# Expert 0's gate/up bias matmuls issued ahead of the routing wait, and the PE warm-up matmuls moved to another PSUM bank

A Trainium2 kernel in raw Bass, reviewed for correctness before it was run.

## The reference

~~~python
import math
import jax, jax.numpy as jnp
from jax import lax
import numpy as np
D_MODEL = 1024
BATCH = 1
SEQ = 256
DEPTH = 1
D_MIX = D_MODEL
ATT_HEADS = 8
HEAD_DIM = 64
D_ATT = ATT_HEADS * HEAD_DIM
CONV_GROUPS = 8
D_CONV = D_MIX - D_ATT
CONV_WIDTH = 31
Q_BLOCK = 128
N_EXPERTS = 32
TOP_K = 4
D_FF = 1024
SWIGLU_LIMIT = 7.0
SWIGLU_ALPHA = 1.702
RMS_EPS = 1e-6
LN_EPS = 1e-5
MASK_VALUE = -1e30
D_IN = 3 * D_ATT + ATT_HEADS + 2 * D_CONV
kernel_name = "hybrid_fox_conformer_moe_layer"
def rmsnorm(x, g):
    xf = x.astype(jnp.float32)
    y = xf * lax.rsqrt(jnp.mean(xf * xf, axis=-1, keepdims=True) + RMS_EPS)
    return (y * g.astype(jnp.float32)).astype(x.dtype)
def layernorm(x, g, b):
    xf = x.astype(jnp.float32)
    mu = jnp.mean(xf, axis=-1, keepdims=True)
    var = jnp.mean(jnp.square(xf - mu), axis=-1, keepdims=True)
    y = (xf - mu) * lax.rsqrt(var + LN_EPS)
    return (y * g.astype(jnp.float32) + b.astype(jnp.float32)).astype(x.dtype)
def forgetting_attention(q, k, v, log_f):
    B, H, T, Dh = q.shape
    scale = 1.0 / math.sqrt(Dh)
    c = lax.cumsum(log_f, axis=2)
    k_pos = jnp.arange(T)
    n_blocks = T // Q_BLOCK
    def one_block(i):
        start = i * Q_BLOCK
        q_blk = lax.dynamic_slice_in_dim(q, start, Q_BLOCK, axis=2)
        c_blk = lax.dynamic_slice_in_dim(c, start, Q_BLOCK, axis=2)
        s = jnp.einsum('bhqd,bhkd->bhqk', q_blk, k).astype(jnp.float32) * scale
        s = s + c_blk[..., :, None] - c[..., None, :]
        q_pos = start + jnp.arange(Q_BLOCK)
        causal = k_pos[None, :] <= q_pos[:, None]
        s = jnp.where(causal, s, MASK_VALUE)
        p = jax.nn.softmax(s, axis=-1).astype(v.dtype)
        return jnp.einsum('bhqk,bhkd->bhqd', p, v)
    o = lax.map(one_block, jnp.arange(n_blocks))
    o = jnp.transpose(o, (1, 0, 3, 2, 4))
    return o.reshape(B, T, H * Dh)
def conformer_conv(glu_in, w_dw, b_dw, ln_g, ln_b):
    a, g = jnp.split(glu_in, 2, axis=-1)
    u = a * jax.nn.sigmoid(g)
    y = lax.conv_general_dilated(
        u, w_dw[:, None, :], window_strides=(1,),
        padding=[(CONV_WIDTH - 1, 0)],
        dimension_numbers=('NWC', 'WIO', 'NWC'),
        feature_group_count=D_CONV) + b_dw
    y = layernorm(y, ln_g, ln_b)
    return jax.nn.silu(y)
def moe_ffn(x, w_router, b_router, w_gu, b_gu, w_down, b_down):
    logits = (x @ w_router + b_router).astype(jnp.float32)
    top_vals, top_idx = lax.top_k(logits, TOP_K)
    top_w = jax.nn.softmax(top_vals, axis=-1)
    gates = jnp.sum(jax.nn.one_hot(top_idx, N_EXPERTS, dtype=jnp.float32)
                    * top_w[..., None], axis=1).astype(x.dtype)
    def expert(acc, params):
        wgu_e, bgu_e, wd_e, bd_e, gate_e = params
        h = x @ wgu_e + bgu_e
        hg, hu = h[:, :D_FF], h[:, D_FF:]
        hg = jnp.minimum(hg, SWIGLU_LIMIT)
        hu = jnp.clip(hu, -SWIGLU_LIMIT, SWIGLU_LIMIT)
        act = (hu + 1.0) * (hg * jax.nn.sigmoid(SWIGLU_ALPHA * hg))
        y = act @ wd_e + bd_e
        return acc + gate_e[:, None] * y, None
    acc0 = jnp.zeros_like(x)
    out, _ = lax.scan(expert, acc0, (w_gu, b_gu, w_down, b_down, gates.T))
    return out
def setup_inputs(seed: int = 0) -> dict:
    key = jax.random.key(seed)
    ks = jax.random.split(key, 20)
    f32 = jnp.float32
    nrm = lambda k, shape, s: jax.random.normal(k, shape, f32) * s
    return {
        "x": nrm(ks[0], (BATCH, SEQ, D_MODEL), 1.0),
        "norm_mix_g": 1.0 + nrm(ks[1], (D_MODEL,), 0.02),
        "w_in": nrm(ks[2], (D_MODEL, D_IN), D_MODEL ** -0.5),
        "b_f": jax.random.uniform(ks[3], (ATT_HEADS,), f32, 1.0, 5.0),
        "b_glu": nrm(ks[4], (2 * D_CONV,), 0.02),
        "w_dw": nrm(ks[5], (CONV_WIDTH, D_CONV), CONV_WIDTH ** -0.5),
        "b_dw": nrm(ks[6], (D_CONV,), 0.02),
        "ln_g": 1.0 + nrm(ks[7], (D_CONV,), 0.02),
        "ln_b": nrm(ks[8], (D_CONV,), 0.02),
        "w_out": nrm(ks[9], (D_MIX, D_MODEL), D_MIX ** -0.5),
        "norm_ffn_g": 1.0 + nrm(ks[10], (D_MODEL,), 0.02),
        "w_router": nrm(ks[11], (D_MODEL, N_EXPERTS), D_MODEL ** -0.5),
        "b_router": nrm(ks[12], (N_EXPERTS,), 0.01),
        "w_gu": nrm(ks[13], (N_EXPERTS, D_MODEL, 2 * D_FF), D_MODEL ** -0.5),
        "b_gu": nrm(ks[14], (N_EXPERTS, 2 * D_FF), 0.02),
        "w_down": nrm(ks[15], (N_EXPERTS, D_FF, D_MODEL), D_FF ** -0.5),
        "b_down": nrm(ks[16], (N_EXPERTS, D_MODEL), 0.02),
        "norm_final_g": 1.0 + nrm(ks[17], (D_MODEL,), 0.02),
    }
def reference(x, norm_mix_g, w_in, b_f, b_glu, w_dw, b_dw, ln_g, ln_b, w_out,
              norm_ffn_g, w_router, b_router, w_gu, b_gu, w_down, b_down,
              norm_final_g):
    B, T, D = x.shape
    h = x
    for _ in range(DEPTH):
        xn = rmsnorm(h, norm_mix_g)
        proj = xn @ w_in
        o0 = 0
        q = proj[..., o0:o0 + D_ATT]; o0 += D_ATT
        k = proj[..., o0:o0 + D_ATT]; o0 += D_ATT
        v = proj[..., o0:o0 + D_ATT]; o0 += D_ATT
        f_logit = proj[..., o0:o0 + ATT_HEADS]; o0 += ATT_HEADS
        glu_in = proj[..., o0:o0 + 2 * D_CONV] + b_glu
        heads = lambda t: jnp.transpose(t.reshape(B, T, ATT_HEADS, HEAD_DIM), (0, 2, 1, 3))
        log_f = jax.nn.log_sigmoid((f_logit + b_f).astype(jnp.float32))
        log_f = jnp.transpose(log_f, (0, 2, 1))
        att_o = forgetting_attention(heads(q), heads(k), heads(v), log_f)
        conv_o = conformer_conv(glu_in, w_dw, b_dw, ln_g, ln_b)
        mixed = jnp.concatenate([att_o, conv_o], axis=-1)
        h = h + mixed @ w_out
        hn = rmsnorm(h, norm_ffn_g).reshape(B * T, D)
        h = h + moe_ffn(hn, w_router, b_router, w_gu, b_gu, w_down, b_down).reshape(B, T, D)
    return rmsnorm(h, norm_final_g)
_drawn_inputs = setup_inputs
def setup_inputs(seed=0):
    import zlib
    import numpy as np
    out = dict(_drawn_inputs(seed))
    spreads = {}
    factors = {'b_gu': 5.555, 'b_down': 6.379, 'norm_final_g': 2.869}
    for name, (base, spread) in spreads.items():
        noise = np.random.default_rng([zlib.crc32(name.encode()), seed]).standard_normal(out[name].shape)
        drawn = base * np.exp(spread * noise) if base else spread * noise
        out[name] = __import__('jax').numpy.asarray(drawn.astype(out[name].dtype))
    for name, factor in factors.items():
        out[name] = (out[name] * factor).astype(out[name].dtype)
    return out
~~~

## The kernel before

This version passed the check below.

Parts that the change does not touch are left out, as marked.

~~~python
from contextlib import ExitStack
import concourse.bass as bass
import numpy as np
from concourse import mybir
F32 = mybir.dt.float32
BF16 = mybir.dt.bfloat16
I32 = mybir.dt.int32
U32 = mybir.dt.uint32
ALU = mybir.AluOpType
ACT = mybir.ActivationFunctionType
AX = mybir.AxisListType
P = 128
TOP_K = 4
Q_BLOCK = 128
SWIGLU_LIMIT = 7.0
SWIGLU_ALPHA = 1.702
RMS_EPS = 1e-6
LN_EPS = 1e-5
MASK_VALUE = -1e30
SENTINEL = 3e38
SLOTS = 11
SLOT = 4096
UNIT = 2048
BLOCK = 512
CAP = 64
def hybrid_layer(nc, x, norm_mix_g, w_in, b_f, b_glu, w_dw, b_dw, ln_g, ln_b, w_out, norm_ffn_g,
                 w_router, b_router, w_gu, b_gu, w_down, b_down, norm_final_g, out):
    _, SEQ, D = x.shape
    HEADS = b_f.shape[0]
    D_CONV = b_dw.shape[0]
    D_ATT = D - D_CONV
    DH = D_ATT // HEADS
    TAPS = w_dw.shape[0]
    E = w_router.shape[1]
    D_FF = w_down.shape[1]
    TB = SEQ // P
    KB = D // P
    CB = D_CONV // P
    FB = D_FF // P
    HALF = D // 2
    PAD = TAPS - 1
    SCALE = float(DH) ** -0.5
    assert SEQ == 2 * P == 2 * Q_BLOCK and D == D_FF == 1024 and D_ATT == D_CONV == HALF == 512
    assert DH == 64 and SEQ % CAP == 0 and E <= P
    PIECES = ["glu_a", "glu_g", "q", "k", "v", "out_conv", "out_att"]
    PIECE_COLS = {"q": 0, "k": D_ATT, "v": 2 * D_ATT,
                  "glu_a": 3 * D_ATT + HEADS, "glu_g": 3 * D_ATT + HEADS + D_CONV}
    F_COL = 3 * D_ATT
    PIECE_SLOT = {"glu_a": 2, "glu_g": 3, "q": 4, "k": 5, "v": 6, "out_conv": 9, "out_att": 10}
    UP_CHUNKS, DOWN_CHUNKS = KB // 2, FB // 4
    CHUNKS = UP_CHUNKS + DOWN_CHUNKS
    PAIRS = E // 2
# ... lines 53 to 58 left out
    GROUPS = [(0, [0, 1, 2, 3]), (0, [4, 5, 6, 7])] + [(1, [h, h + 1]) for h in range(0, HEADS, 2)]
    with ExitStack() as ctx:
        def sb(name, shape, dt):
            return ctx.enter_context(nc.sbuf_tensor(name, shape, dt))
        def sem(name):
            return ctx.enter_context(nc.semaphore(name))
# ... lines 65 to 86 left out
        ROWS_SLOT, CONV_SLOT, KEYS_SLOT = 1, 7, 8
# ... lines 88 to 107 left out
        GAIN_SLOT = (CHUNKS * E + CHUNKS) % SLOTS
        final_gain = ring[:, GAIN_SLOT * SLOT:GAIN_SLOT * SLOT + D]
        bgu_rows = sb("bgu_rows", [P, HALF], F32)
        extra_sel = sb("extra_sel", [P, 2, 2, CAP], F32)
        ident = sb("ident", [P, P], F32)
        ident_b = sb("ident_b", [P, P], BF16)
        causal = sb("causal", [P, P], BF16)
# ... lines 115 to 120 left out
        G_MIX, B_A, B_G, B_DW, LN_G, LN_B, G_FFN = 0, 8, 12, 16, 20, 24, 28
# ... lines 122 to 139 left out
        over_all = sb("over_all", [1, 1], I32)
        select = sb("select", [P, TB, CAP], BF16)
        weighted = sb("weighted", [P, TB, 2 * CAP], F32)
        resid = ctx.enter_context(nc.psum_tensor("resid", [P, TB, D], F32))
        work = ctx.enter_context(nc.psum_tensor("work", [P, 4, 512], F32))
        GATE_BANK, UP_BANK, TURN_BANK, OUT_BANK = range(4)
        S_BANKS, T_BANK, O_BANK = (2, 3, 1, 2, 1, 2), 3, 0
        x_in = [sem(f"x_in{t}") for t in range(TB)]
        vecs_in, dw_in, wf_in, bf_in = sem("vecs_in"), sem("dw_in"), sem("wf_in"), sem("bf_in")
        bgu_in, router_in, final_gain_in = sem("bgu_in"), sem("router_in"), sem("final_gain_in")
        bdown_in, decay_in, result_out = sem("bdown_in"), sem("decay_in"), sem("result_out")
        glu_in = [{name: sem(f"{name}_in{half}") for name in PIECES[:2]} for half in range(2)]
# ... lines 152 to 180 left out
        FIRST = 2
        OPS = TAPS - FIRST + 2
        BANK_OF = {n: (n - 1) % 4 for n in range(1, 10)} | {10: 1, 11: 0}
        LN_BANK = 2
        HALVES = 2 * TB
        HT_BANKS = ((1, 2), (0, 1))
        LOGITS_BANKS = (3, 2)
# ... lines 188 to 198 left out
        def extras(eng, one, total):
            with eng.If(total > 0):
                with eng.Fori(0, E) as e:
                    more = eng.value_load(over[0:1, 0, bass.ds(e, 1)], min_val=0, max_val=1)
                    before = eng.value_load(over[0:1, 1, bass.ds(e, 1)], min_val=0, max_val=E)
                    with eng.If(more > 0):
                        with eng.Fori(0, SEQ // CAP - 1) as r:
                            one(e, r + 1, before * (SEQ // CAP - 1) + r)
        block = ctx.enter_context(nc.Block())
        @block.sync
        def _(sp):
# ... lines 210 to 222 left out
            for name in PIECES[2:]:
# ... lines 224 to 230 left out
                if name == "q":
                    sp.dma_start(bgu_rows[:, :], b_gu.rearrange("e (r n) -> (e r) n", n=HALF)).then_inc(bgu_in, 16)
            released = {ROWS_SLOT: ((vecs_turned, 1), (taps_turned, 1)),
                        PIECE_SLOT["glu_a"]: ((proj_done, 5),), PIECE_SLOT["glu_g"]: ((proj_done, 5),), PIECE_SLOT["q"]: ((proj_done, 7),),
# ... lines 235 to 278 left out
        def _(pool):
            nc.gpsimd.memset(ident[:, :], 0.0).then_inc(ident_step, 1)
            pool.wait_ge(ident_step, 1)
            nc.gpsimd.affine_select(out=ident[:, :], in_=ident[:, :], compare_op=ALU.not_equal, fill=1.0,
                                    base=0, pattern=[[-1, P]], channel_multiplier=1).then_inc(ident_ready, 1)
            nc.gpsimd.memset(wf_sb[:, :, :], 0.0).then_inc(wf_zeroed, 1)
# ... lines 285 to 323 left out
        def _(act):
# ... lines 325 to 329 left out
            act.wait_ge(ident_ready, 1)
            nc.scalar.activation(stat[:, 15:16], ident[:, 0:1], ACT.Sqrt)
            for t in range(TB):
                act.wait_ge(x_in[t], 16)
# ... lines 334 to 346 left out
            act.wait_ge(bf_in, 16)
            nc.scalar.activation(fg[:, 0, :], work[0:HEADS, 0, 0:SEQ], ACT.Identity, bias=bf_col[:, :]).then_inc(proj_copied, 1)
            act.wait_ge(fg_step, 1)
            nc.scalar.activation(fg[:, 2, :], fg[:, 1, :], ACT.Exp).then_inc(decay_exp, 1)
# ... lines 351 to 354 left out
            for c in range(CB):
                act.wait_ge(proj_done, 2 + c)
                nc.scalar.activation(conv_y[:, c, :], work[:, (1 + c) % 4, SEQ:2 * SEQ], ACT.Sigmoid,
                                     bias=cols[:, B_G + c:B_G + c + 1])
                nc.scalar.activation(u_pad[:, c, PAD:PAD + SEQ], work[:, (1 + c) % 4, 0:SEQ], ACT.Identity,
                                     bias=cols[:, B_A + c:B_A + c + 1]).then_inc(proj_copied, 1)
                act.wait_ge(u_ready, c + 1)
                nc.scalar.activation(conv_y[:, c, :], u_pad[:, c, 0:SEQ], ACT.Identity, scale=dw_cols[:, c, 0:1],
                                     bias=cols[:, B_DW + c:B_DW + c + 1]).then_inc(taps_started, 1)
                nc.scalar.activation(conv_odd[:, c, :], u_pad[:, c, 1:1 + SEQ], ACT.Copy, scale=dw_cols[:, c, 1:2]).then_inc(taps_started, 1)
            act.wait_ge(decay_ready, 2)
# ... lines 366 to 384 left out
            def exps(g):
# ... lines 386 to 390 left out
                for n in range(len(heads)):
                    done = nc.scalar.activation(probs(g)[:, n * w:(n + 1) * w], work[:, S_BANKS[g], n * w:(n + 1) * w],
                                                ACT.Exp, scale=SCALE, bias=amax[:, g, n:n + 1], accum_out=asum[:, g, n:n + 1])
                done.then_inc(exp_done, 1)
            def copy_output(qb):
# ... lines 396 to 406 left out
            for c in range(CB):
                done = nc.scalar.activation(ln_tmp[:, c, :], conv_y[:, c, :], ACT.Sigmoid,
                                            scale=cols[:, LN_G + c:LN_G + c + 1], bias=cols[:, LN_B + c:LN_B + c + 1])
            done.then_inc(swish_sig, 1)
            copy_values(11)
# ... lines 412 to 450 left out
            act.wait_ge(moe_zeroed, 2)
            nc.scalar.activation(gates_t[0:E, :], work[0:E, TURN_BANK, 0:SEQ], ACT.Copy).then_inc(gates_t_ready, 1)
            def expert_pass(n):
                act.wait_ge(gate_clamped, n + 1)
                nc.scalar.activation(sig_h, gate_h, ACT.Sigmoid, scale=SWIGLU_ALPHA).then_inc(sig_ready, 1)
                act.wait_ge(act_turned, n + 1)
                nc.scalar.activation(act_t_flat, work[:, GATE_BANK, :], ACT.Copy).then_inc(act_t_ready, 1)
            def copy_scatter(pair, buffer, rows, scattered_before):
                act.wait_ge(weighted_turned, pair + 1)
                if scattered_before is not None:
                    act.wait_ge(scattered, scattered_before)
                nc.scalar.activation(scatter_sb[buffer][0:rows, :], work[0:rows, TURN_BANK, 0:TB * P], ACT.Copy).then_inc(scatter_ready, 1)
            def copy_half(buffer, parity, h):
                return nc.scalar.activation(y_sb[buffer][h][parity * CAP:(parity + 1) * CAP, :],
                                            work[h * CAP:(h + 1) * CAP, OUT_BANK, :], ACT.Copy)
            def copy_results(n, buffer, parity):
                act.wait_ge(slots_used, n * CHUNKS + CHUNKS)
# ... lines 468 to 476 left out
            def extra(e, r, o):
                expert_pass(o + E)
                copy_scatter(o + PAIRS, 0, CAP, (o + PAIRS) * HALVES)
                copy_results(o + E, 0, 0)
            for e in range(E):
# ... lines 482 to 488 left out
            for t in range(TB):
                for h in range(2):
                    act.wait_ge(scattered, total * (HALVES * (SEQ // CAP - 1)) + (HALVES * (PAIRS - 1) + 2 * t + h + 1))
                    mean_square(resid[:, t, h * HALF:(h + 1) * HALF], work[:, GATE_BANK + h, :],
                                stat[:, 2 * t + h:2 * t + h + 1], o_squared)
                act.wait_ge(o_mean, 2 * t + 2)
                nc.scalar.activation(stat[:, 8 + t:9 + t], stat[:, 6 + t:7 + t], ACT.Sqrt).then_inc(o_root, 1)
        @block.vector
        def _(dve):
            V = nc.vector
# ... lines 499 to 514 left out
            dve.wait_ge(ident_ready, 1)
            V.tensor_reduce(f_sum[:, :], ident[:, :].rearrange("p (i h) -> p h i", i=4)[:, 0:HEADS, :], AX.X, ALU.add).then_inc(f_sum_ready, 1)
            for t in range(TB):
                inv_rms(t, stat[:, t:t + 1], (stat[:, 2 + t:3 + t], stat[:, 4 + t:5 + t]), stat[:, 6 + t:7 + t],
# ... lines 519 to 521 left out
            for n in range(4):
                t, g = n // 2, n % 2
                dve.wait_ge(xn_turned, n + 1)
                V.tensor_tensor(xn_t[:, 4 * g:4 * g + 4, t * P:(t + 1) * P], work[:, n, :].rearrange("p (k t) -> p k t", k=4),
                                cols[:, G_MIX + 4 * g:G_MIX + 4 * g + 4].unsqueeze(2).to_broadcast([P, 4, P]),
                                ALU.mult).then_inc(xnt_ready, 1)
            dve.wait_ge(proj_copied, 1)
# ... lines 529 to 573 left out
            dve.wait_ge(mean_done, 1)
            V.tensor_tensor(conv_y, conv_y, work[:, LN_BANK, 0:SEQ].unsqueeze(1).to_broadcast([P, CB, SEQ]), ALU.subtract)\
                .then_inc(centred, 1)
            def normalise(g):
# ... lines 578 to 583 left out
                view = probs(g).rearrange("p (n w) -> p n w", w=w)
                V.tensor_tensor(view, view, asum[:, g, 0:n].unsqueeze(2).to_broadcast([P, n, w]), ALU.mult)\
                    .then_inc(probs_ready, 1)
            def copy_turned(g):
# ... lines 588 to 599 left out
            dve.wait_ge(ln_step, 1)
            V.tensor_tensor(conv_y, conv_y, ln_s[:, 0, :].unsqueeze(1).to_broadcast([P, CB, SEQ]), ALU.mult)\
                .then_inc(normed, 1)
            for c in range(CB):
# ... lines 604 to 626 left out
            def copy_h_turned(t, g):
                dve.wait_ge(h_turned, 2 * t + g + 1)
                V.tensor_tensor(h_t[t][:, 4 * g:4 * g + 4, :], work[:, HT_BANKS[t][g], :].rearrange("p (k t) -> p k t", k=4),
                                cols[:, G_FFN + 4 * g:G_FFN + 4 * g + 4].unsqueeze(2).to_broadcast([P, 4, P]),
                                ALU.mult).then_inc(ht_ready, 1)
            def less_first_part(t, cut, casts):
# ... lines 633 to 639 left out
            def choose():
# ... lines 641 to 657 left out
                V.tensor_tensor(chosen[:, :, :], others[:, :, 0:E], logits[:, :, 0:E], ALU.not_equal).then_inc(choice_ready, 1)
                V.tensor_tensor(weights[:, :, :], logits[:, :, 0:E], top8[:, :, 0:1].to_broadcast([P, TB, E]), ALU.subtract)\
                    .then_inc(top_diff, 1)
                dve.wait_ge(choice_ready, 1)
# ... lines 662 to 688 left out
            dve.wait_ge(places_done, 1)
            V.tensor_tensor(place[:, :, 0:E], work[:, TURN_BANK, 0:TB * E].rearrange("p (t e) -> p t e", t=TB), chosen[:, :, :],
                            ALU.mult).then_inc(place_ready, 1)
            dve.wait_ge(place_ready, 1)
            def select_tokens(e, r, g):
                dve.wait_ge(gathered, g)
                for t in range(TB):
                    done = V.tensor_scalar(select[:, t, :], count[:, bass.ds(r * CAP, CAP)], place[:, t, bass.ds(e, 1)], None,
                                           ALU.is_equal)
                done.then_inc(select_ready, 1)
            def weigh_tokens(e, r, parity, turned_before):
                if turned_before is not None:
                    dve.wait_ge(weighted_turned, turned_before)
                for t in range(TB):
                    done = V.tensor_scalar(weighted[:, t, parity * CAP:(parity + 1) * CAP], count[:, bass.ds(r * CAP, CAP)],
                                           place[:, t, bass.ds(e, 1)], gates[:, t, bass.ds(e, 1)], ALU.is_equal, ALU.mult)
                done.then_inc(weighted_ready, 1)
            def expert_pass(n):
                dve.wait_ge(slots_used, n * CHUNKS + UP_CHUNKS)
                V.tensor_scalar(gate_h, work[:, GATE_BANK, :], SWIGLU_LIMIT, None, ALU.min).then_inc(gate_clamped, 1)
                V.tensor_scalar(up_h, work[:, UP_BANK, :], SWIGLU_LIMIT, -SWIGLU_LIMIT, ALU.min, ALU.max).then_inc(up_clamped, 1)
                dve.wait_ge(gate_clamped, n + 1)
                dve.wait_ge(sig_ready, n + 1)
# ... lines 712 to 716 left out
            def copy_tokens(g):
                dve.wait_ge(gathered, g + 1)
                V.tensor_tensor(tok_t, work[:, OUT_BANK, :].rearrange("p (k c) -> p k c", k=KB),
                                cols[:, G_FFN:G_FFN + KB].unsqueeze(2).to_broadcast([P, KB, CAP]), ALU.mult).then_inc(tok_t_ready, 1)
            select_tokens(0, 0, 0)
            copy_tokens(0)
# ... lines 723 to 725 left out
            then(V.reciprocal(top_s[:, 1, :], top_s[:, 0, :]))
            V.tensor_tensor(gates[:, :, :], weights[:, :, :], top_s[:, 1, :].unsqueeze(2).to_broadcast([P, TB, E]), ALU.mult)\
                .then_inc(gates_ready, 1)
            dve.wait_ge(gates_ready, 1)
            then(V.tensor_scalar(over_f[:, 0, :], work[0:1, TURN_BANK, TB * E:TB * E + E], float(CAP), None, ALU.is_gt))
            then(V.memset(over_f[:, 3, :], 1.0))
            then(V.tensor_tensor_scan(over_f[:, 1, :], over_f[:, 3, :], over_f[:, 0, :], 0.0, ALU.mult, ALU.add))
# ... lines 733 to 743 left out
            def extra(e, r, o):
# ... lines 745 to 747 left out
                V.tensor_copy(extra_sel[:, :, :, :].rearrange("p u h c -> p (u h) c"),
                              ident[:, bass.ds(4 * e, 4)].unsqueeze(2).to_broadcast([P, 4, CAP])).then_inc(extra_sel_ready, 1)
                expert_pass(o + E)
            dve.wait_ge(slots_used, E * CHUNKS)
            V.tensor_copy(y_sb[(E - 1) // 2 % 2][0][CAP:P, :], work[0:CAP, OUT_BANK, :]).then_inc(y_ready, 1)
            extras(dve, extra, experts_over(dve))
            dve.wait_ge(final_gain_in, 16)
# ... lines 755 to 763 left out
        def _(pe):
            def mm(out_, lhsT, rhs, start, stop):
                return nc.tensor.matmul(out_, lhsT, rhs, start=start, stop=stop, skip_group_check=True)
            def keep_warm(n, out_):
                for _ in range(n):
                    mm(out_, ident[:, :], ident[:, :], True, True)
            pe.wait_ge(ident_ready, 1)
            keep_warm(8, resid[:, 0, 0:P])
            def turn_normed(n):
                t, g = n // 2, n % 2
                pe.wait_ge(xn_ready, t + 1)
                for j in range(4):
                    last = nc.tensor.transpose(work[:, n, j * P:(j + 1) * P], xn[:, t, (4 * g + j) * P:(4 * g + j + 1) * P], ident[:, :])
                last.then_inc(xn_turned, 1)
            def start_with_x(t, h):
                return mm(resid[:, t, h * HALF:(h + 1) * HALF], ident[:, :], x_sb[:, t, h * HALF:(h + 1) * HALF], True, False)
            pe.wait_ge(x_in[0], 16)
            start_with_x(0, 0)
# ... lines 782 to 784 left out
            pe.wait_ge(vecs_in, 16 * 6)
            nc.tensor.transpose(work[:, 3, 0:28], vec_rows, ident[0:28, 0:28])
            for b in range(2):
                last = nc.tensor.transpose(work[:, 3, G_FFN + b:G_FFN + KB:2], gain_rows[:, b:2 * P:2], ident[0:KB // 2, 0:KB // 2])
            last.then_inc(vecs_turned, 1)
            turn_normed(2)
            pe.wait_ge(cols_ready, 1)
            turn_normed(3)
            def arrived(name):
                pe.wait_ge(piece_in[name], 16)
            def columns(bank, at, name, c):
                for kb in range(KB):
                    last = mm(work[:, bank, at:at + SEQ], piece(name)[:, kb, c * P:(c + 1) * P], xn_t[:, kb, :], kb == 0, kb == KB - 1)
                return last
            start_with_x(1, 0)
# ... lines 800 to 802 left out
            for kb in range(KB):
                i = kb % 4
                last = mm(work[32 * i:32 * i + 32, 0, 0:SEQ], wf_sb[:, kb, :], xn_t[:, kb, :], kb < 4, kb >= 4)
            last.then_inc(f_done, 1)
            pe.wait_ge(dw_in, 16)
            for c in range(CB):
                last = nc.tensor.transpose(work[:, 3, 32 * c:32 * c + TAPS], dw_rows[:, c * P:(c + 1) * P], ident[0:TAPS, 0:TAPS])
            last.then_inc(taps_turned, 1)
            def add_f_parts():
                pe.wait_ge(f_sum_ready, 1)
                pe.wait_ge(f_copied, 1)
                mm(work[0:HEADS, 0, 0:SEQ], f_sum[:, :], f_parts, True, True).then_inc(proj_done, 1)
            for c in range(CB):
                if c == 2:
# ... lines 817 to 834 left out
            def channel_mean(at):
                return mm(work[:, LN_BANK, at:at + SEQ], mean_w[:, :], channel_sum, True, True)
            def values(n, blocks):
                for kb in blocks:
                    last = mm(work[:, BANK_OF[n], :], xn_t[:, kb, (n - 10) * P:(n - 9) * P], piece("v")[:, kb, :], kb == 0, kb == KB - 1)
                return last
            def scores(g):
                qb, heads = GROUPS[g]
                bank, w = S_BANKS[g], 512 // len(heads)
                if g >= 4:
                    pe.wait_ge(exp_done, g - 1)
                keys = (qb + 1) * P
                for n, h in enumerate(heads):
                    mm(work[:, bank, n * w:n * w + keys], q_aug[:, h, qb * P:(qb + 1) * P], k_aug[:, h, 0:keys], True, False)
                    last = mm(work[:, bank, n * w + qb * P:n * w + keys], ident_b[:, :], causal[:, :], False, True)
                last.then_inc(scores_done, 1)
            def turn(g):
                pe.wait_ge(probs_ready, g + 1)
                if g >= 1:
                    pe.wait_ge(probs_t_ready, g)
                else:
                    pe.wait_ge(exp_done, 2)
                for b in range(4):
                    last = nc.tensor.transpose(work[:, T_BANK, b * P:(b + 1) * P], probs(g)[:, b * P:(b + 1) * P], ident[:, :])
                last.then_inc(probs_turned, 1)
            def weigh_values(g):
                qb, heads = GROUPS[g]
                pe.wait_ge(probs_t_ready, g + 1)
                if g == 0:
                    pe.wait_ge(proj_copied, 11)
                if g == 2:
                    pe.wait_ge(att_copied, 1)
                b = 0
                for h in heads:
                    to = work[DH * (h % 2):DH * (h % 2) + DH, O_BANK, (h // 2) * P:(h // 2 + 1) * P]
                    for s in range(qb + 1):
                        last = mm(to, v_sb[:, s, h * DH:(h + 1) * DH], probs_t[:, g % 2, b * P:(b + 1) * P], s == 0, s == qb)
                        b += 1
                last.then_inc(att_done, 1)
            def project(name, t, h, blocks=range(4)):
                for kb in blocks:
                    last = mm(resid[:, t, h * HALF:(h + 1) * HALF],
                              (conv_y if name == "out_conv" else att_y)[:, kb, t * P:(t + 1) * P],
                              piece(name)[:, kb, h * HALF:(h + 1) * HALF], False, False)
                return last
            arrived("v")
            pe.wait_ge(proj_copied, 6)
            values(10, range(0, 3))
            pe.wait_ge(decay_in, 32)
            pe.wait_ge(proj_copied, 8)
            scores(0)
            pe.wait_ge(proj_copied, 9)
            scores(1)
            values(10, range(3, 5))
            pe.wait_ge(consts_ready, 5)
            pe.wait_ge(tap_done, CB * OPS)
            pe.wait_ge(exp_done, 1)
            channel_mean(0).then_inc(mean_done, 1)
            values(10, range(5, KB)).then_inc(proj_done, 1)
            values(11, range(0, 3))
            pe.wait_ge(squares_summed, 1)
            channel_mean(SEQ).then_inc(var_done, 1)
            values(11, range(3, KB)).then_inc(proj_done, 1)
            turn(0)
            pe.wait_ge(proj_copied, 10)
            scores(2)
            turn(1)
            weigh_values(0)
            pe.wait_ge(var_ready, 1)
            scores(3)
            weigh_values(1)
            pe.wait_ge(conv_ready, 1)
            arrived("out_conv")
            project("out_conv", 0, 0, range(0, 2))
            fill = [("out_conv", 0, 1), ("out_att", 0, 0), ("out_att", 0, 1), ("out_conv", 1, 0), ("out_conv", 1, 1)]
            arrived("out_att")
            def fill_in(count_):
                for _ in range(count_):
                    name, t, h = fill.pop(0)
                    if (name, t, h) == ("out_att", 0, 0):
                        pe.wait_ge(att_copied, 1)
                    last = project(name, t, h)
                    if (name, t, h) == ("out_att", 0, 1):
                        last.then_inc(h_done, 1)
                    if (name, t, h) == ("out_conv", 1, 1):
                        last.then_inc(conv_added, 1)
            project("out_conv", 0, 0, range(2, 4))
            turn(2)
            scores(4)
            fill_in(1)
            weigh_values(2)
            turn(3)
            scores(5)
            fill_in(1)
            weigh_values(3)
            turn(4)
            fill_in(1)
            weigh_values(4)
            turn(5)
            fill_in(1)
            weigh_values(5)
            def turn_h(t, g):
                if t == 0:
                    pe.wait_ge(h_copied, 1)
                    pe.wait_ge(exp_done, len(GROUPS))
                else:
                    pe.wait_ge(h1_copied, g + 1)
                    if g > 0:
                        pe.wait_ge(ht_ready, 1)
                for j in range(4):
                    last = nc.tensor.transpose(work[:, HT_BANKS[t][g], j * P:(j + 1) * P], hn[t][:, (4 * g + j) * P:(4 * g + j + 1) * P],
                                               ident[:, :])
                last.then_inc(h_turned, 1)
            def route(t, blocks):
                for kb in blocks:
                    last = mm(work[:, LOGITS_BANKS[t], 0:E], h_t[t][:, kb, :], wr_sb[:, kb, :], kb == 0, kb == KB - 1)
                return last
            turn_h(0, 0)
            turn_h(0, 1)
            fill_in(1)
            pe.wait_ge(att_copied, 2)
            project("out_att", 1, 0).then_inc(h_done, 1)
            project("out_att", 1, 1).then_inc(h_done, 1)
            turn_h(1, 0)
            pe.wait_ge(router_in, 32)
            pe.wait_ge(ht_ready, 2)
            pe.wait_ge(probs_t_ready, len(GROUPS))
            route(0, range(0, KB // 2))
            turn_h(1, 1)
            route(0, range(KB // 2, KB)).then_inc(logits_done, 1)
            pe.wait_ge(ht_ready, 3)
            route(1, range(0, KB // 2))
            pe.wait_ge(ht_ready, 4)
            route(1, range(KB // 2, KB)).then_inc(logits_done, 1)
            keep_warm(8, work[:, GATE_BANK, 0:P])
            pe.wait_ge(chosen_ready, 1)
            for t in range(TB):
                for s in range(t + 1):
                    mm(work[:, TURN_BANK, t * E:(t + 1) * E], (upto if s == t else ones_b)[:, :], chosen_b[:, s, :], s == 0, s == t)
            for s in range(TB):
                last = mm(work[0:1, TURN_BANK, TB * E:TB * E + E], ones_b[:, 0:1], chosen_b[:, s, :], s == 0, s == TB - 1)
            last.then_inc(places_done, 1)
            def gather(g):
                pe.wait_ge(select_ready, g + 1)
                for kb in range(KB):
                    for n in range(3 * TB):
                        last = mm(work[:, OUT_BANK, kb * CAP:(kb + 1) * CAP], hn_parts[n // 3][n % 3][:, kb * P:(kb + 1) * P],
                                  select[:, n // 3, :], n == 0, n == 3 * TB - 1)
                last.then_inc(gathered, 1)
            def turn_gates():
                pe.wait_ge(gates_ready, 1)
                pe.wait_ge(over_ready, 1)
                for t in range(TB):
                    last = nc.tensor.transpose(work[0:E, TURN_BANK, t * P:(t + 1) * P], gates[:, t, :], ident[:, :])
                last.then_inc(gates_turned, 1)
            def add_bdown():
                pe.wait_ge(bdown_in, 16)
                pe.wait_ge(gates_t_ready, 1)
                for t in range(TB):
                    for h in range(2):
                        mm(resid[:, t, h * HALF:(h + 1) * HALF], gates_t[:, t * P:(t + 1) * P], bdown_sb[:, h * HALF:(h + 1) * HALF], False, False)
            def scatter(buffer, t, h, rows=P):
                mm(resid[:, t, h * HALF:(h + 1) * HALF], scatter_sb[buffer][0:rows, t * P:(t + 1) * P], y_sb[buffer][h][0:rows, :],
                   False, False).then_inc(scattered, 1)
            def turn_weights():
                for t in range(TB):
                    last = nc.tensor.transpose(work[:, TURN_BANK, t * P:(t + 1) * P], weighted[:, t, :], ident[:, :])
                last.then_inc(weighted_turned, 1)
            def slot_arrived(e, i):
                pe.wait_ge(slot_full[slot_of(e, i)], 16 * uses_of(e, i))
            def bias(e):
                for bank in (GATE_BANK, UP_BANK):
                    for h in range(2):
                        row = 4 * e + 2 * bank + h
                        mm(work[CAP * h:CAP * (h + 1), bank, :], ident[:, row:row + 1].to_broadcast([P, CAP]), bgu_rows[:, :], True, False)
            def extra_bias(e, o):
                pe.wait_ge(extra_sel_ready, o + 1)
                for bank in (GATE_BANK, UP_BANK):
                    mm(work[:, bank, :], extra_sel[:, bank, :, :].rearrange("p h c -> p (h c)"), bgu_rows[:, :], True, False)
            def up(e, g, arrived_chunk, slot, is_first=False):
                pe.wait_ge(tok_t_ready, g + 1)
                for kb in range(KB):
                    if is_first and kb == KB // 2:
                        turn_gates()
                    if kb % 2 == 0:
                        arrived_chunk(kb // 2)
                    w = chunk(slot(kb // 2))
                    for bank in (GATE_BANK, UP_BANK):
                        for h in range(2):
                            c = kb % 2 * UNIT + bank * D_FF + h * HALF
                            last = mm(work[CAP * h:CAP * (h + 1), bank, :], tok_t[:, kb, :], w[:, c:c + HALF], False, kb == KB - 1)
                    if kb % 2 == 1:
                        last.then_inc(slots_used, 1)
                    elif is_first and kb == 0:
                        last.then_inc(first_unit_used, 1)
            def turn_act(n):
                pe.wait_ge(act_ready, n + 1)
                for j in range(4):
                    last = nc.tensor.transpose(work[:, GATE_BANK, j * P:(j + 1) * P], gate_h[:, j * P:(j + 1) * P], ident[:, :])
                last.then_inc(act_turned, 1)
            def down(n, arrived_chunk, slot):
                pe.wait_ge(act_t_ready, n + 1)
                for m in range(DOWN_CHUNKS):
                    arrived_chunk(UP_CHUNKS + m)
                    w = chunk(slot(UP_CHUNKS + m))
                    for b in range(4):
                        f = 4 * m + b
                        lhsT = act_t[:, f % 4, (f // 4) * CAP:(f // 4 + 1) * CAP]
                        for h in range(2):
                            last = mm(work[CAP * h:CAP * (h + 1), OUT_BANK, :], lhsT, w[:, b * D + h * HALF:b * D + (h + 1) * HALF],
                                      f == 0, f == FB - 1)
                    last.then_inc(slots_used, 1)
            def expert(e):
                pair, parity, before = e // 2, e % 2, (e // 2 + 1) % 2
                bias(e)
                up(e, e, lambda i: slot_arrived(e, i), lambda i: slot_of(e, i), is_first=(e == 0))
                if e > 0:
                    pe.wait_ge(y_ready, e)
                gather(e + 1)
                if e == 2:
                    add_bdown()
                if e > 1:
                    pe.wait_ge(scatter_ready, pair)
                    scatter(before, parity, 0)
                if parity == 1:
                    pe.wait_ge(weighted_ready, e + 1)
                    turn_weights()
                turn_act(e)
                if e > 1:
                    scatter(before, parity, 1)
                pe.wait_ge(tok_t_ready, e + 2)
                down(e, lambda i: slot_arrived(e, i), lambda i: slot_of(e, i))
            pe.wait_ge(part_pool, 1)
            pe.wait_ge(part_last, 2)
            gather(0)
            pe.wait_ge(bgu_in, 16)
            for e in range(E):
                expert(e)
            pe.wait_ge(scatter_ready, PAIRS)
            pe.wait_ge(y_ready, E)
            scatter((PAIRS - 1) % 2, 0, 0)
            pe.wait_ge(y_last, 1)
            scatter((PAIRS - 1) % 2, 0, 1)
            for h in range(2):
                scatter((PAIRS - 1) % 2, 1, h)
            def extra(e, r, o):
                gather(o + (E + 1))
                extra_bias(e, o)
                up(e, o + (E + 1), lambda i: pe.wait_ge(slot_full[slot_of(E, i)], o * 16 + 16 * uses_of(E, i)),
                   lambda i: slot_of(E, i))
                pe.wait_ge(scatter_ready, o + PAIRS)
                pe.wait_ge(weighted_ready, o + (E + 1))
                turn_weights()
                turn_act(o + E)
                down(o + E, lambda i: pe.wait_ge(slot_full[slot_of(E, i)], o * 16 + 16 * uses_of(E, i)), lambda i: slot_of(E, i))
                pe.wait_ge(scatter_ready, o + (PAIRS + 1))
                pe.wait_ge(y_ready, o + (E + 1))
                for t in range(TB):
                    for h in range(2):
                        scatter(0, t, h, CAP)
            extras(pe, extra, experts_over(pe))
_INS = ["x", "norm_mix_g", "w_in", "b_f", "b_glu", "w_dw", "b_dw", "ln_g", "ln_b", "w_out", "norm_ffn_g",
        "w_router", "b_router", "w_gu", "b_gu", "w_down", "b_down", "norm_final_g"]
def kernel(**inputs):
    import concourse.bacc as bacc
    from concourse.bass_utils import run_bass_kernel_spmd
    nc = bacc.Bacc("TRN2", target_bir_lowering=False, num_devices=1, dynamic_dma_scratch_size=1024)
    arrays, args = {}, []
    for name in _INS:
        a = np.ascontiguousarray(inputs[name])
        arrays[f"in_{name}"] = a
        args.append(nc.dram_tensor(f"in_{name}", a.shape, mybir.dt.from_np(a.dtype), kind="ExternalInput").ap())
    result = nc.dram_tensor("result", inputs["x"].shape, F32, kind="ExternalOutput").ap()
    hybrid_layer(nc, *args, result)
    return run_bass_kernel_spmd(nc, [arrays], core_ids=[0]).results[0]["result"]
~~~

## The change

The PE used to spend the time between the router matmuls and `chosen_ready` on eight throwaway warm-up matmuls. The change fills that gap with useful work. Expert 0's bias rows are written into the gate and up banks there, so `expert(0)` can start directly with `up`. Because the gate bank now holds live data, the warm-up is cut to two matmuls and pointed at the turn bank, which the place-counting matmuls overwrite next.

~~~diff
--- before.py
+++ after.py
@@ -965,9 +965,16 @@
             pe.wait_ge(ht_ready, 3)
             route(1, range(0, KB // 2))
             pe.wait_ge(ht_ready, 4)
             route(1, range(KB // 2, KB)).then_inc(logits_done, 1)
-            keep_warm(8, work[:, GATE_BANK, 0:P])
+            def bias(e):
+                for bank in (GATE_BANK, UP_BANK):
+                    for h in range(2):
+                        row = 4 * e + 2 * bank + h
+                        mm(work[CAP * h:CAP * (h + 1), bank, :], ident[:, row:row + 1].to_broadcast([P, CAP]), bgu_rows[:, :], True, False)
+            pe.wait_ge(bgu_in, 16)
+            bias(0)
+            keep_warm(2, work[:, TURN_BANK, 0:P])
             pe.wait_ge(chosen_ready, 1)
             for t in range(TB):
                 for s in range(t + 1):
                     mm(work[:, TURN_BANK, t * E:(t + 1) * E], (upto if s == t else ones_b)[:, :], chosen_b[:, s, :], s == 0, s == t)
@@ -1001,13 +1008,8 @@
                     last = nc.tensor.transpose(work[:, TURN_BANK, t * P:(t + 1) * P], weighted[:, t, :], ident[:, :])
                 last.then_inc(weighted_turned, 1)
             def slot_arrived(e, i):
                 pe.wait_ge(slot_full[slot_of(e, i)], 16 * uses_of(e, i))
-            def bias(e):
-                for bank in (GATE_BANK, UP_BANK):
-                    for h in range(2):
-                        row = 4 * e + 2 * bank + h
-                        mm(work[CAP * h:CAP * (h + 1), bank, :], ident[:, row:row + 1].to_broadcast([P, CAP]), bgu_rows[:, :], True, False)
             def extra_bias(e, o):
                 pe.wait_ge(extra_sel_ready, o + 1)
                 for bank in (GATE_BANK, UP_BANK):
                     mm(work[:, bank, :], extra_sel[:, bank, :, :].rearrange("p h c -> p (h c)"), bgu_rows[:, :], True, False)
@@ -1045,9 +1047,10 @@
                                       f == 0, f == FB - 1)
                     last.then_inc(slots_used, 1)
             def expert(e):
                 pair, parity, before = e // 2, e % 2, (e // 2 + 1) % 2
-                bias(e)
+                if e > 0:
+                    bias(e)
                 up(e, e, lambda i: slot_arrived(e, i), lambda i: slot_of(e, i), is_first=(e == 0))
                 if e > 0:
                     pe.wait_ge(y_ready, e)
                 gather(e + 1)
@@ -1066,9 +1069,8 @@
                 down(e, lambda i: slot_arrived(e, i), lambda i: slot_of(e, i))
             pe.wait_ge(part_pool, 1)
             pe.wait_ge(part_last, 2)
             gather(0)
-            pe.wait_ge(bgu_in, 16)
             for e in range(E):
                 expert(e)
             pe.wait_ge(scatter_ready, PAIRS)
             pe.wait_ge(y_ready, E)
~~~

## The check

The check is the build for the chip, then a run in the instruction-level simulator with its race detector on. The run must end, and the outputs must be finite and agree with the reference within bounds. The ways it can end:

A. it passes
B. a data race: two accesses to the same memory (SBUF, PSUM or DRAM) that nothing orders, a PSUM bank conflict among them
C. a semaphore race: a wait that different increments can meet, or an increment or clear that is not ordered with a wait and can change what the wait sees
D. deadlock or hang: instructions wait on each other for ever, whether the build finds the cycle, the simulator stops, or the run times out
E. NaN or inf turns up in an output or on the way
F. wrong values: finite, but they differ from the reference by more than the check allows
G. a read of memory that was never written or still holds another tile's data, or an access out of bounds
H. the build refuses the kernel: no space, an operand or instruction that the hardware rules do not allow, or a check of the builder such as low-precision accumulation
I. the chip stops the program with an error

## The review, before the run

**The warm-up target, bank 2 (least trust).**
- `GATE_BANK, UP_BANK, TURN_BANK, OUT_BANK = range(4)` makes TURN_BANK 2. `LOGITS_BANKS = (3, 2)` puts the logits of token block 1 in bank 2 as well.
- `route` writes them with `mm(work[:, LOGITS_BANKS[t], 0:E], ...)`, so block 1's logits are `work[:, 2, 0:32]` on all 128 partitions.
- The PE order after the change is: `route(1, range(KB // 2, KB)).then_inc(logits_done, 1)`, `pe.wait_ge(bgu_in, 16)`, four bias matmuls, `keep_warm(2, work[:, TURN_BANK, 0:P])`, and only then `pe.wait_ge(chosen_ready, 1)`.
- The warm-up writes `work[:, 2, 0:128]` with start=True. That covers the 32 logit columns and replaces them with identity values.

The reader of those logits is in code not shown, but it cannot start before `logits_done` reaches 2. That is the increment on the last matmul of `route(1, ...)`. The reader must copy or combine the values into the SBUF `logits` used by `choose()`.

For the warm-up to be safe, the PE would have to wait on something that follows this read. The only wait in between is `bgu_in`. That is a DMA completion issued by SP at the "q" piece, and it says nothing about the logits. `chosen_ready` does follow the read, but it comes after the warm-up.

The old code was ordered. Its warm-up went to bank 0, and bank 2 was first rewritten by the place counts after `chosen_ready`.

The four bias matmuls in between (fp32, N = 512) give the reader some microseconds. The values may therefore often survive, but time is not order. The write and the read share bank, quadrants and bytes. An overlap in time would also be the PSUM bank collision that the Trainium skill's PSUM page describes. If the reader is late, block 1 routes on identity rows.

**Banks 0 and 1, early bias.**
- The last visible users are `turn_h(1, 0)` in bank 0 and `turn_h(1, 1)` in bank 1, from `HT_BANKS[1] = (0, 1)`.
- `pe.wait_ge(ht_ready, 4)` stands before the bias, so all four DVE copies are complete.
- The old warm-up already wrote bank 0 at this point. Bank 1 has no later visible reader until `expert_pass(0)`.

**Accumulation bits.**
- `bias(0)` starts partitions 0–63 and 64–127 of each bank separately, so each zero region is its own pair of quadrants.
- `up` follows with start=False. Between them come the warm-up (bank 2), place counts (bank 2) and `gather(0)` (bank 3); `turn_gates` (bank 2) comes inside `up`. Nothing clears banks 0 or 1.
- Leaving the warm-up on bank 0 would have destroyed the bias, so moving it was necessary.

**Inputs.** `bgu_rows` is guarded by the moved `bgu_in` wait, one DMA and 16 increments. `ident` has been ready since the start. Rows 0–3 are the right ones for e = 0.

**Deadlock.** The `bgu_in` DMA is issued early and depends on no later PE work shown, so waiting for it sooner closes no visible cycle.

**Counts.** `bias` increments no semaphore. `if e > 0: bias(e)` gives each expert its bias exactly once. `slots_used`, `gathered`, `tok_t_ready` and `y_ready` are unchanged. The closure `bias` is defined before both of its uses.

**Later experts and extras.** The order for e ≥ 1 is as before, and `extra_bias` is untouched.

**Numerics.** The same sums are formed in the same order if no overwrite happens.

The missing order is a write-after-read between the PE warm-up and the engine that takes block 1's logits out of bank 2. A race detector that follows semaphores should report it even where timing spares the values.

Chances: A 6%, B 86%, C 1%, D 1%, E 0.5%, F 4%, G 1%, H 0.25%, I 0.25%.

Forecast: B.

## The result

The version failed with a data race.

~~~text
PsumBankConflict: PSUM bank conflict (core 0): DVE READ(work) and the earlier PE WRITE(work) both use PSUM bank 6, partitions 0-31, and nothing orders them: the earlier instruction is PE instruction #340 and engine DVE is only synchronized with PE instructions through #334. Two engines may not access one 2048-byte PSUM bank within the same 32-partition quadrant at the same time, reads included and whether or not their bytes overlap (here partitions 0-127 on PE and 0-127 on DVE): the bank is one single-ported RAM per partition and the hardware does not arbitrate. On trn2 the NEFF runs to completion and NRT reports TRAINIUM_NC_ERROR_TYPE_PSUM_COLLISION (NRT_EXEC_COMPLETED_WITH_ERR, code 1004), a colliding read can return corrupted data and a colliding Activation or DVE write is mostly dropped; measured for every pairing of a PE write, an Activation read or write and a DVE read or write in one block, clean across quadrants and across banks. Order the two with a semaphore wait, or put them on different banks. (neuron-cc's scheduler fences such pairs, in a pass concourse does not run; Tile serializes the accesses to each PSUM bank.)
Prior Instruction I-2690 :  PE Matmult out=[dt.float32@work_set+1024:[[2048, 128], [1, 128]]] in=[dt.float32@ident_set:[[128, 128], [1, 128]], dt.float32@ident_set:[[128, 128], [1, 128]]] start_tensor_calc=True stop_tensor_calc=True tile_size=(128, 128) tile_position=(0, 0) 
Current Instruction I-1557 : DVE TensorScalarPtr wait:S[logits_done]>=2 out=[dt.float32@logits_set+36:[[72, 128], [1, 32]]] in=[dt.float32@work_set+1024:[[2048, 128], [1, 32]], dt.float32@stat_set+15:[[16, 128], [1, 1]], dt.float32@br_row_set:[[32, 128], [1, 32]]] op0=AluOpType.mult reverse0=False op1=AluOpType.add reverse1=False apply_transpose=False is_tensor_scalar_addr=False is_scalar_tensor_tensor=True is_tensor_tensor_scan=False negate_second_output=False  update:S[logits_scaled]++1
~~~

## The repair

A later version passed the same check. Against the failing version:

~~~diff
--- before.py
+++ after.py
@@ -966,20 +966,20 @@
             route(1, range(0, KB // 2))
             pe.wait_ge(ht_ready, 4)
             route(1, range(KB // 2, KB)).then_inc(logits_done, 1)
             def bias(e):
                 for bank in (GATE_BANK, UP_BANK):
                     for h in range(2):
                         row = 4 * e + 2 * bank + h
                         mm(work[CAP * h:CAP * (h + 1), bank, :], ident[:, row:row + 1].to_broadcast([P, CAP]), bgu_rows[:, :], True, False)
             pe.wait_ge(bgu_in, 16)
+            keep_warm(2, work[:, GATE_BANK, 0:P])
             bias(0)
-            keep_warm(2, work[:, TURN_BANK, 0:P])
             pe.wait_ge(chosen_ready, 1)
             for t in range(TB):
                 for s in range(t + 1):
                     mm(work[:, TURN_BANK, t * E:(t + 1) * E], (upto if s == t else ones_b)[:, :], chosen_b[:, s, :], s == 0, s == t)
             for s in range(TB):
                 last = mm(work[0:1, TURN_BANK, TB * E:TB * E + E], ones_b[:, 0:1], chosen_b[:, s, :], s == 0, s == TB - 1)
             last.then_inc(places_done, 1)
             def gather(g):
                 pe.wait_ge(select_ready, g + 1)
~~~

## Why

**The fault.** Two names stand for one PSUM bank. `GATE_BANK, UP_BANK, TURN_BANK, OUT_BANK = range(4)` makes TURN_BANK 2, and `LOGITS_BANKS = (3, 2)` puts the logits of token block 1 in bank 2. The matmuls in `route(1, ...)` write them to columns 0 to 31 of `work[:, 2, :]`.

The changed PE stream then runs in this order:
1. `route(1, range(KB // 2, KB)).then_inc(logits_done, 1)`
2. `pe.wait_ge(bgu_in, 16)`
3. `bias(0)`, which writes banks 0 and 1
4. `keep_warm(2, work[:, TURN_BANK, 0:P])`, which writes columns 0 to 127 of bank 2
5. `pe.wait_ge(chosen_ready, 1)`

DVE takes block 1's logits out of bank 2 once `logits_done` reaches 2. That wait orders the read after step 1. Nothing orders step 4 after the read, because `bgu_in` is a DMA completion and `chosen_ready` comes one step too late.

**The message.** The reader is the `TensorScalarPtr` with `wait:S[logits_done]>=2`. It reads 32 columns at `work_set+1024` and writes `logits_set+36`. A bank holds 512 fp32 values, so element 1024 is the start of bank 2 of `work`. The message's bank 6 fits `resid` filling four banks (2 × 1024 × 4 bytes per partition) with `work` after it.

The earlier access is a PE matmul of `ident` by `ident` into 128 columns at the same address, which is the warm-up. DVE is synchronized with PE only through #334, and the conflicting matmul is #340. If #334 is the last matmul of `route(1, ...)` and waits carry no number, four bias matmuls and two warm-ups end exactly at 340. The numbering rule is not shown, but the printed operands identify the warm-up without it.

The check fires on bank and quadrant alone. Here the bytes overlap as well, since the warm-up covers all 32 logit columns.

**The repair.** Naming GATE_BANK in the warm-up removes the conflict. Bank 2 is then next written by the place counts, which follow `pe.wait_ge(chosen_ready, 1)`. Bank 0 is free at this point: its last content, from `turn_h(1, 0)`, has been copied out before `pe.wait_ge(ht_ready, 4)` passes. The version before the change already warmed up on bank 0 here and passed.

Moving the warm-up ahead of `bias(0)` does not remove the race, but the new bank makes it necessary. After the bias, a start=True warm-up on bank 0 would overwrite 128 columns of the gate bias. It would also clear the written bits of the whole bank in all four quadrants, so `up`, which accumulates, would overwrite the rest of the gate bias. Placed before it, the warm-up is itself overwritten by the bias matmuls, in PE program order. Moving the line while keeping TURN_BANK would leave the race (not run).

This is a cure, since the conflicting write is gone. The early `bias(0)`, the earlier `bgu_in` wait and `if e > 0:` stay in the passing version, so they were not at fault.

**Not settled.** The run stopped at the conflict, so it does not show whether block 1's logits were wrong in value. The word "earlier" suggests that the warm-up came first in the simulator, but no values are printed.

## On a chip

Yes, it could do harm: if the two overlap in time, the Trainium skill's PSUM page and the message give a PSUM collision, status 1004 and corrupted reads, and if the warm-up lands first, the code has DVE read identity values as block 1's logits. If the DVE read finishes before the warm-up starts, this pair does no harm. No chip run is shown.

## The review in hindsight

The review was right, in cause and in letter. The deciding step was to resolve both constants to numbers: "`LOGITS_BANKS = (3, 2)` puts the logits of token block 1 in bank 2 as well". It then looked for a wait that follows the read and found that "The only wait in between is `bgu_in`". It also inferred the DVE reader's earliest start from `logits_done` without seeing that reader's line, and the message's `wait:S[logits_done]>=2` bears this out.

A weak sentence: "The values may therefore often survive". It rests on a guess of "some microseconds" for four matmuls, with no figure for the delay of the DVE read. The message lists the PE write as the earlier access, so this run gives that guess no support. The review did not build on it, because it added that time is not order.

The closed suspicions held up: early bias, accumulation bits, the `bgu_in` wait and the counts all remain in the version that passed. One remark there was too wide: "so moving it was necessary" holds for a warm-up placed after `bias(0)`, but the repair keeps the warm-up on bank 0 and puts it before the bias.

## What to carry to other kernels

When a scratch or warm-up write moves to another PSUM bank, resolve every name of that bank to its number and list what is still live there, including data whose reader runs on another engine. Where it touches a 32-partition quadrant that the read also uses, the write needs a wait that follows that read; an unrelated wait or some matmuls in between order nothing. Where the scratch bank is about to be started afresh by the same engine, put the scratch write before that start, because a start=True matmul after it destroys the data it covers and clears the bank's written bits in the quadrants it writes. The scratch write still has to follow the last read of what the bank held before in the quadrants it writes.
